# A change to a kernel

A Trainium2 kernel in Tile for eight cores. Each change is traced through the code before it is run; then its result is given, and at the end why.

## The inputs

From the reference program:

~~~python
D_MODEL = 1024
BATCH = 1
SEQ = 512
DEPTH = 1
N_META = 16
ATTN_HEADS = 4
ATTN_HEAD_DIM = 64
ATTN_VALUE_DIM = 2 * ATTN_HEAD_DIM
ATTN_WIDTH = ATTN_HEADS * ATTN_VALUE_DIM
CONV_WIDTH = D_MODEL - ATTN_WIDTH
CONV_K = 3
MIX_WIDTH = ATTN_WIDTH + CONV_WIDTH
IN_PROJ_WIDTH = 3 * ATTN_WIDTH + 3 * CONV_WIDTH
N_EXPERTS = 16
EC_CAPACITY_FACTOR = 2
D_FF_EXPERT = 2 * D_MODEL
ROPE_THETA = 10000.0
Q_BLOCK = 128
NORM_EPS = 1e-6
kernel_name = "hymba_diffattn_shortconv_ec_moe"
_drawn_inputs = setup_float32
def setup_float32(seed: int = 0) -> dict:
    key = jax.random.key(0)
    ks = jax.random.split(key, 20)
    f32 = jnp.float32
    nrm = lambda k, shape, s: jax.random.normal(k, shape, f32) * s
    gain = lambda k, shape: 1.0 + 0.02 * jax.random.normal(k, shape, f32)
    return {
        "x": nrm(ks[0], (BATCH, SEQ, D_MODEL), 1.0),
        "meta_tokens": nrm(ks[1], (N_META, D_MODEL), 1.0),
        "mix_norm_g": gain(ks[2], (DEPTH, D_MODEL)),
        "w_in": nrm(ks[3], (DEPTH, D_MODEL, IN_PROJ_WIDTH), D_MODEL ** -0.5),
        "conv_w": nrm(ks[4], (DEPTH, CONV_K, CONV_WIDTH), CONV_K ** -0.5),
        "lambda_q1": nrm(ks[5], (DEPTH, ATTN_HEAD_DIM), 0.1),
        "lambda_k1": nrm(ks[6], (DEPTH, ATTN_HEAD_DIM), 0.1),
        "lambda_q2": nrm(ks[7], (DEPTH, ATTN_HEAD_DIM), 0.1),
        "lambda_k2": nrm(ks[8], (DEPTH, ATTN_HEAD_DIM), 0.1),
        "attn_subln_g": gain(ks[9], (DEPTH, ATTN_VALUE_DIM)),
        "w_out": nrm(ks[10], (DEPTH, MIX_WIDTH, D_MODEL), MIX_WIDTH ** -0.5),
        "ffn_norm_g": gain(ks[11], (DEPTH, D_MODEL)),
        "w_router": nrm(ks[12], (DEPTH, D_MODEL, N_EXPERTS), D_MODEL ** -0.5),
        "w_gate": nrm(ks[13], (DEPTH, N_EXPERTS, D_MODEL, D_FF_EXPERT), D_MODEL ** -0.5),
        "w_up": nrm(ks[14], (DEPTH, N_EXPERTS, D_MODEL, D_FF_EXPERT), D_MODEL ** -0.5),
        "w_down": nrm(ks[15], (DEPTH, N_EXPERTS, D_FF_EXPERT, D_MODEL), D_FF_EXPERT ** -0.5),
        "final_norm_g": gain(ks[16], (D_MODEL,)),
    }
def setup_float32(seed=0):
    import zlib
    import numpy as np
    out = dict(_drawn_inputs(seed))
    spreads = {}
    factors = {'lambda_q1': 8.0,
     'lambda_k2': 2.9,
     'attn_subln_g': 5.13,
     'ffn_norm_g': 4.893,
     'final_norm_g': 2.848}
    for name, (base, spread) in spreads.items():
        noise = np.random.default_rng([zlib.crc32(name.encode()), seed]).standard_normal(out[name].shape)
        drawn = base * np.exp(spread * noise) if base else spread * noise
        out[name] = __import__('jax').numpy.asarray(drawn.astype(out[name].dtype))
    for name, factor in factors.items():
        out[name] = (out[name] * factor).astype(out[name].dtype)
    return out
def setup_inputs():
    return {k: jnp.asarray(v).astype(jnp.bfloat16) for k, v in setup_float32(0).items()}
~~~

## The kernel

This version passes the check below. Parts that the changes do not touch are left out, as marked.

~~~python
import contextlib
import ml_dtypes
import numpy as np
import concourse.bass as bass
from concourse import mybir
from concourse.libnrt import PhysicalAddress, get_dma_mask_from_physical, logical_to_physical_core_id
BF = mybir.dt.bfloat16
F16 = mybir.dt.float16
F32 = mybir.dt.float32
ALU = mybir.AluOpType
ACT = mybir.ActivationFunctionType
AX = mybir.AxisListType
GROUPS = [list(range(8))]
L = 528
CAP = 66
OWN = 64
OT = 80
D = 1024
KT = 8
TILES = [(16, 128), (144, 128), (272, 128), (400, 128), (0, 16)]
HALVES = [(0, 272), (272, 256)]
TINY = 1.5e-38
RING = 14
def input_shard_spec():
    ax = ("core_a", "core_b", "hbm")
    return {
        "w_gate": (None, ax, None, None),
        "w_up": (None, ax, None, None),
        "w_down": (None, ax, None, None),
    }
# ... lines 31 to 46 left out
def kernel(tc, ins, outs):
    nc = tc.nc
    V, S, G, T, SP = nc.vector, nc.scalar, nc.gpsimd, nc.tensor, nc.sync
# ... lines 50 to 60 left out
    iota_d = nc.inline_tensor(np.tile(np.arange(CAP), (128, 1)).astype(bf), name="iota_tab")
    def sync_dep(a, b):
        tc.add_manual_dep(
            a.ins, b.ins.name,
            mybir.DependencyInfo(mybir.DependencyClass.Sync, mybir.DependencyReason.DATA),
            reason="pace",
        )
    with contextlib.ExitStack() as es:
        cp = es.enter_context(tc.sbuf_pool(name="const", bufs=1))
        ring = es.enter_context(tc.sbuf_pool(name="ring", bufs=RING))
        sp = es.enter_context(tc.sbuf_pool(name="work", bufs=1))
# ... lines 72 to 77 left out
        def big(name, dt=F32, shape=(128, 2, 512)):
            return ps2.tile(list(shape), dt, name=name, tag="big")
        def acc(name, dt=F32, shape=(128, 2, 512)):
            return psa.tile(list(shape), dt, name=name, tag="acc")
        def small(name, shape, dt=F32):
            return ps1.tile(list(shape), dt, name=name, tag="small")
        class Slab:
            def __init__(self, pool, nbytes, name, tag):
                self.ap = pool.tile([128, nbytes // 4], F32, name=name, tag=tag)[:]
                self.pos = 0
            def take(self, shape, dt=F32):
                size = 4 if dt == F32 else 2
                n = int(np.prod(shape[1:])) * size
                w = self.ap[0:shape[0], self.pos // 4:(self.pos + n + 3) // 4]
                self.pos += (n + 3) // 4 * 4
                assert self.pos <= self.ap.shape[1] * 4, (self.pos, self.ap.shape)
                w = w if dt == F32 else w.bitcast(dt)
                w = w[:, 0:n // size]
                if len(shape) == 2:
                    return w
                lab = "abcd"[:len(shape) - 1]
                kw = {ch: v for ch, v in zip(lab, shape[1:])}
                return w.rearrange("p (" + " ".join(lab) + ") -> p " + " ".join(lab), **kw)
        def rtile(name, shape, dt=F32):
            return Slab(rq, 2112, name, "rq").take(shape, dt)
        def fslab(name):
            return Slab(ring, 8192, name, "ring")
        F0, F1, F2, F3, F4, F5, F6 = [fslab(f"F{i}") for i in range(7)]
        T1 = Slab(sp, 16896, "T1a", "T1")
        T2 = Slab(sp, 16384, "T2a", "T2")
        T3 = Slab(sp, 18432, "T3a", "T3")
        T4 = Slab(sp, 10560, "T4a", "T4")
        ms = contextlib.ExitStack()
        ET = mybir.EngineType
        ms.enter_context(tc.manual_schedule(engines={ET.PE, ET.Activation, ET.DVE, ET.Pool, ET.SP}))
        xown = sp.tile([128, KT, OT], BF, name="xown")
        xt = T3.take([128, 5, D], BF)
        wqk = F0.take([128, KT, 2, 64], BF)
        wv = F1.take([128, KT, 128], BF)
# ... lines 117 to 119 left out
        ident = cp.tile([128, 128], BF, name="ident")
        gmix = cp.tile([8, 128], BF, name="gmix")
        grow = cp.tile([32, 128], BF, name="grow")
        lamv = cp.tile([1, 4, 64], BF, name="lamv")
        eselT = cp.tile([32, 2, 128], F16, name="eselT")
        gfr = cp.tile([1, D], BF, name="gfr")
        onesr = cp.tile([1, OWN], BF, name="onesr")
        epsT = cp.tile([128, 512], BF, name="epsT")
        iotaT = cp.tile([128, CAP], BF, name="iotaT")
        warm = cp.tile([1, 8], F32, name="warm")
        ss = sp.tile([128, 5], F32, name="ss")
        dm = cp.tile([128, 512], BF, name="dm")
        V.memset(dm[:], 0.0)
        V.memset(warm[:], 0.0)
        V.memset(ss[:], 1.0)
        V.memset(grow[:], 0.0)
        S.dma_start(out=ident[:], in_=id_d[:, :])
        S.dma_start(out=gmix[:], in_=ins["mix_norm_g"].rearrange("o (k p) -> (o k) p", p=128))
        S.dma_start(out=xt[0:16, 4, :], in_=meta[:, :])
        S.activation(warm[:], warm[:], ACT.Exp)
        for i in range(4):
            SP.dma_start(out=xt[:, i, :], in_=x[128 * i:128 * i + 128, :])
        pid = nc.sync.partition_id()
        gid = nc.gpsimd.partition_id()
        def wcol(dst, off, n, mul):
            SP.dma_start(out=dst, in_=w_in[:, bass.ds(mul + off, n)].rearrange("(k p) f -> p k f", p=128))
# ... lines 146 to 150 left out
        for b in (2, 0, 1):
            wcol(wx[:, :, b, :], 1536 + 512 * b, 64, pid * 64)
        wo_a = T3.take([128, 4, D], BF)
        wo_c = T2.take([128, 8, D], BF)
        wo = ins["w_out"][0]
# ... lines 156 to 162 left out
        def paced(dst, src):
            d = SP.dma_start(out=dst, in_=src)
            depth = 4 if len(prev) < 2 + 4 * RING else 8
            if len(prev) > depth:
                sync_dep(d, prev[-depth])
            prev.append(d)
        extra = {}
        def load(j):
            e, w = divmod(j, 12)
            if j in (14, 16):
                tag = "T1" if j == 14 else "T3"
                extra[0] = Slab(sp, 16896 if j == 14 else 18432, f"W{j}", tag)
            t = extra[0] if 14 <= j < 18 else Slab(ring, 8192, f"W{j}", "ring")
            if w < 8:
                for nm in ("w_gate", "w_up"):
                    p = gu[nm, e, w] = t.take([128, KT, 256], BF)
                    for hf in range(2):
                        yield
                        paced(p[:, 4 * hf:4 * hf + 4, :],
                              ins[nm][0, e][512 * hf:512 * hf + 512, 256 * w:256 * w + 256].rearrange("(k p) f -> p k f", p=128))
            else:
                q = w - 8
                p = wdt[e, q] = t.take([128, 16, 256], BF)
# ... lines 186 to 189 left out
        def stream():
            for j in range(24):
                yield from load(j)
            while True:
                yield
        pieces = stream()
        next(pieces)
        loaded = [0]
        def load_to(n):
            while loaded[0] < min(int(4 * n), 96):
                next(pieces)
                loaded[0] += 1
        wr16 = rtile("wr16", [16, 64, 16], BF)
        smalls = [
# ... lines 204 to 207 left out
            (iotaT[:], iota_d[:, :]),
            (gfr[:], ins["final_norm_g"][None, :]),
        ]
        for i, (dst, src) in enumerate(smalls):
            load_to((i + 1) / 2)
            SP.dma_start(out=dst, in_=src)
        load_to(RING - 7)
        def zero_bank(ap, m, n):
            T.matmul(ap, zz[:, 0:m], zz[:, 0:n], start=True, stop=False)
        zz = cp.tile([1, 512], BF, name="zz")
        neghalf = cp.tile([128, 8], F32, name="neghalf")
        onesf = cp.tile([128, 128], F32, name="onesf")
        onesb = cp.tile([128, 1], BF, name="onesb")
        Kc = cp.tile([128, 4], F32, name="Kc")
        identf = cp.tile([128, 128], F32, name="identf")
        identh = cp.tile([128, 128], F16, name="identh")
        G.memset(neghalf[:], -0.5)
        G.memset(onesb[:], 1.0)
        for i in range(4):
            G.memset(Kc[:, i:i + 1], 511.0 - 128.0 * i)
        V.memset(zz[:], 0.0)
        V.memset(onesr[:], 1.0)
        V.memset(onesf[:], 1.0)
        wqh = F1.take([128, KT, 128], F16)
# ... lines 232 to 255 left out
        def dummy(t, n, w=512):
            for _ in range(n):
                T.matmul(t[:, 0, 0:w], dm[:, 0:128], dm[:, 0:w], start=True, stop=True)
        dacc = acc("dacc")
        dummy(dacc, 6)
        junk = rtile("junk", [128, D], BF)
        xT = T1.take([128, KT, L], BF)
        rstd = sp.tile([128, 5], F32, name="rstd")
        gm = cp.tile([128, KT], F32, name="gm")
        g1 = cp.tile([128, KT], F32, name="g1")
        g2 = cp.tile([128, KT], F32, name="g2")
# ... lines 267 to 272 left out
        def row_rstd(c):
            G.tensor_scalar(rstd[:, c], ss[:, c], 1.0 / D, 1e-6, op0=ALU.mult, op1=ALU.add)
            G.tensor_tensor(rstd[:, c], rstd[:, c], neghalf[:, c], op=ALU.pow)
        def table_rows(t):
            for n in (32, 64):
                G.tensor_copy(t[n:2 * n], t[0:n])
        gps = big("gps", BF, (128, 8))
        for i in (0, 1, 2, 4, 3):
# ... lines 281 to 287 left out
            if i == 0:
                V.tensor_copy(gm[:], gps[:, 0:8])
            else:
                gsplit.pop(0)()
            S.activation(junk[:n, :], xt[:n, i, :], ACT.Square, accum_out=ss[:n, i:i + 1])
# ... lines 293 to 297 left out
        def qk_split(k):
            src = wqk[:, k].rearrange("p t (h j) -> p t h j", h=2)
            V.tensor_scalar(wqh[:, k].rearrange("p (h t j) -> p t h j", h=2, t=2), src, g1[:, k:k + 1], None, op0=ALU.mult)
            S.activation(wql[:, k].rearrange("p (h t j) -> p t h j", h=2, t=2), src, ACT.Copy, scale=g2[:, k:k + 1])
        for k in range(KT):
            qk_split(k)
        V.tensor_copy(identf[:], ident[:])
        def proj1(dst, hb, w, first, last):
            h0, hn_ = HALVES[hb]
            for k in range(KT):
                T.matmul(dst(hb), w[:, k, :], xT[:, k, h0:h0 + hn_], start=(first and k == 0), stop=(last and k == KT - 1))
        Rps = big("Rps")
        qkp = big("qkp")
        qkd = lambda hb: qkp[:, hb, 0:HALVES[hb][1]]
        proj1(qkd, 0, wqh, True, False)
        proj1(qkd, 1, wqh, True, False)
        for i in (4, 0, 1, 2, 3):
            t0, n = TILES[i]
            hb, c0 = (0, t0) if t0 < 272 else (1, t0 - 272)
            T.matmul(Rps[:, hb, c0:c0 + n], rstd[:n, i:i + 1].to_broadcast([n, 128]), identf[:n, :n], start=True, stop=True)
        proj1(qkd, 0, wql, False, True)
        proj1(qkd, 1, wql, False, True)
        for k in range(KT):
            V.tensor_scalar(wvh[:, k], wv[:, k], g1[:, k:k + 1], None, op0=ALU.mult)
# ... lines 322 to 325 left out
        for hb, (h0, hn_) in enumerate(HALVES):
            hs = slice(h0, h0 + hn_)
            S.copy(Rb[:, hs], Rps[:, hb, 0:hn_])
            G.tensor_tensor(sinR[:, hs], Rb[:, hs], sinT[:, hs], op=ALU.mult)
            V.tensor_tensor(cosR[:, hs], Rps[:, hb, 0:hn_], cosT[:, hs], op=ALU.mult)
# ... lines 331 to 334 left out
        for hb, (h0, hn_) in enumerate(HALVES):
# ... lines 336 to 339 left out
            V.tensor_tensor(t2[64:128, 0:hn_], qkp[0:64, hb, 0:hn_], sinR[64:128, hs], op=ALU.mult)
            V.tensor_tensor(t1[:, 0:hn_], t1[:, 0:hn_], t2[:, 0:hn_], op=ALU.add)
            S.copy(qhi[:, hs], t1[:, 0:hn_])
            for b in (0, 64):
                S.copy(ksh[b:b + 32, hs], t1[b + 32:b + 64, 0:hn_])
        for k in range(KT):
            V.tensor_scalar(wcc[:, k, 0:64], wx[:, k, 2, :], g1[:, k:k + 1], None, op0=ALU.mult)
# ... lines 347 to 349 left out
        mx = sp.tile([128, 5], BF, name="mx")
        def vproj(i):
            t0, n = TILES[i]
            m = 0
            for w in (wvh, wvl):
                for k in range(KT):
                    T.matmul(vps[:n, vsl[i], :], xT[:, k, t0:t0 + n], w[:, k, :], start=(m == 0), stop=(m == 15))
                    m += 1
        def maxpass(i):
            t0, n = TILES[i]
            sps = big("sps")
            for hv in range(2):
                T.matmul(sps[:n, hv, 0:264], qhi[:, t0:t0 + n], ksh[:, 264 * hv:264 * hv + 264], start=True, stop=True)
            V.reduce_max(mx[:n, i:i + 1], sps[:n, :, 0:264], axis=AX.XY)
        for i in range(4):
# ... lines 365 to 373 left out
        ccd = lambda hb: ccps[hb][:, 0:HALVES[hb][1]]
        proj1(ccd, 0, wcc, True, True)
        maxpass(2)
        proj1(ccd, 1, wcc, True, True)
        for i, (t0, n) in enumerate(TILES):
            V.scalar_tensor_tensor(vl[:n, i, :], vps[:n, vsl[i], :], rstd[:n, i:i + 1], vh[:n, i, 0:128], op0=ALU.mult, op1=ALU.subtract)
# ... lines 380 to 382 left out
        xbd = lambda hb: xbp[:, hb, 0:HALVES[hb][1]]
        proj1(xbd, 0, wch, True, False)
        for hb, (h0, hn_) in enumerate(HALVES):
            hs = slice(h0, h0 + hn_)
# ... lines 387 to 389 left out
        G.tensor_tensor(R2, Rb[0:64, :], Rb[0:64, :], op=ALU.mult)
        proj1(xbd, 0, wcl, False, True)
        mrow = big("mrow")
        for i, (t0, n) in enumerate(TILES):
            hb, c0 = (0, t0) if t0 < 272 else (1, t0 - 272)
            T.matmul(mrow[0:1, hb, c0:c0 + n], mx[:n, i:i + 1], ident[:n, :n], start=True, stop=True)
        for hb, (h0, hn_) in enumerate(HALVES):
            V.tensor_scalar(qhi[32:33, h0:h0 + hn_], mrow[0:1, hb, 0:hn_], -1.0 / 256, None, op0=ALU.mult)
        proj1(xbd, 1, wch, True, False)
        for hb, (h0, hn_) in enumerate(HALVES):
            hs = slice(h0, h0 + hn_)
            S.copy(cv[:, hs], ccps[hb][64:128, 0:hn_])
        G.tensor_copy(xown[:, :, 0:64], xT[:, :, bass.ds(gid * 64 + 16, 64)])
        G.tensor_copy(xown[:, :, 64:80], xT[:, :, 0:16])
# ... lines 404 to 407 left out
        def oac(i):
            return oA[:, i, :] if i < 3 else oB[:, i - 3, :]
        def scores(i):
            t0, n = TILES[i]
            sps = big("sps")
            for hv in range(2):
                cs = slice(264 * hv, 264 * hv + 264)
                T.matmul(sps[:n, hv, 0:264], ksh[:, t0:t0 + n], qlo[:, cs], start=True, stop=False)
                T.matmul(sps[:n, hv, 0:264], ksh[:, t0:t0 + n], qhi[:, cs], start=False, stop=False)
                T.matmul(sps[:n, hv, 0:264], klsh[:, t0:t0 + n], qhi[:, cs], start=False, stop=True)
            pfs[i] = rtile("pf", [128, L])
            two = lambda t: t.rearrange("p (a b) -> p a b", a=2)
            S.activation(two(ph[:n, i, :]), sps[:n, :, 0:264], ACT.Exp, scale=0.125)
            S.activation(two(pfs[i])[:n], sps[:n, :, 0:264], ACT.Exp, scale=0.125)
        pfs = {}
        def pl_sub(i):
            n = TILES[i][1]
            V.tensor_tensor(pl[:n, i, :], pfs[i][:n, :], ph[:n, i, :], op=ALU.subtract)
        def pv(i):
            t0, n = TILES[i]
            for grp in (((0, 1, 2), (4, 3)) if i == 4 else ((0, 1, 2, 4, 3),)):
                for qi in grp:
                    q0, qn = TILES[qi]
                    o = oac(qi)
                    qs = slice(q0, q0 + qn)
                    T.matmul(o[:qn], ph[:n, i, qs], vh[:n, i, :], start=False, stop=False)
                    T.matmul(o[:qn, 0:128], ph[:n, i, qs], vl[:n, i, :], start=False, stop=False)
                for qi in grp:
                    q0, qn = TILES[qi]
                    o = oac(qi)
                    qs = slice(q0, q0 + qn)
                    T.matmul(o[:qn], pl[:n, i, qs], vh[:n, i, :], start=False, stop=(i == 4 and qi in (2, 3)))
        def cc_evac(hb):
            h0, hn_ = HALVES[hb]
            hs = slice(h0, h0 + hn_)
            V.tensor_tensor(ccs[:, hs], ccps[hb][0:64, 0:hn_], cv[:, hs], op=ALU.add)
            G.tensor_tensor(ccs[:, hs], ccs[:, hs], R2[:, hs], op=ALU.mult)
        def u_evac(hb):
            h0, hn_ = HALVES[hb]
            hs = slice(h0, h0 + hn_)
            V.tensor_tensor(up[:, 1 + h0:1 + h0 + hn_], xbp[0:64, hb, 0:hn_], ccs[:, hs], op=ALU.mult)
        cc_evac(0)
        cc_evac(1)
        scores(0)
        proj1(xbd, 1, wcl, False, True)
        gps2 = small("gps2", [128, 32], BF)
        T.transpose(gps2[:, 0:32], grow[:, :], ident[0:32, 0:32])
        gcol = cp.tile([128, 32], F32, name="gcol")
# ... lines 456 to 461 left out
        oB = small("oB", [128, 2, 129])
        zero_bank(oA[:].rearrange("p a b -> p (a b)"), 128, 387)
        zero_bank(oB[:].rearrange("p a b -> p (a b)"), 128, 258)
        pv(0)
        V.tensor_scalar(cv, up[:, 0:L], gcol[0:64, 17:18], None, op0=ALU.mult)
        V.scalar_tensor_tensor(cv, up[:, 1:L + 1], gcol[0:64, 18:19], cv, op0=ALU.mult, op1=ALU.add)
        pl_sub(1)
        scores(2)
        V.scalar_tensor_tensor(cv, up[:, 2:L + 2], gcol[0:64, 19:20], cv, op0=ALU.mult, op1=ALU.add)
        V.tensor_tensor(cv, cv, Rb[0:64, :], op=ALU.mult)
        pv(1)
        wrg = cp.tile([128, KT, 16], F32, name="wrg")
        for i in (2, 3):
            G.tensor_copy(epsT[:, 128 * i:128 * i + 128], epsT[:, 128:256])
        lprod = cp.tile([1, 2, 64], F32, name="lprod")
# ... lines 477 to 479 left out
        lsum = cp.tile([1, 2], F32, name="lsum")
        V.reduce_sum(lsum[:], lprod[:], axis=AX.X)
        lexp = cp.tile([1, 2], F32, name="lexp")
        S.activation(lexp[:], lsum[:], ACT.Exp)
        nlam1 = cp.tile([1, 1], F32, name="nlam1")
        nlam = cp.tile([OT, 1], F32, name="nlam")
# ... lines 486 to 491 left out
        cvm = ccs[:, 0:16].unsqueeze(1).to_broadcast([64, 8, 16])
        S.copy(chl[0:64, :, 0:64], cvx)
        S.copy(chl[0:64, :, 64:80], cvm)
        V.scalar_tensor_tensor(nlam1[:], lexp[:, 1:2], -0.2, lexp[:, 0:1], op0=ALU.add, op1=ALU.subtract)
        pv(2)
        pl_sub(3)
# ... lines 498 to 503 left out
        lps = big("lps", F32, (OT, 1))
        T.matmul(lps[:], onesf[0:1, 0:OT], nlam1[:], start=True, stop=True)
        wrp = big("wrp", F32, (128, 16, KT))
        for e in range(16):
            for h in range(2):
                T.matmul(wrp[64 * h:64 * h + 64, e, :], wr16[:, :, e], ident[0:16, h:16:2], start=True, stop=True)
        T1 = Slab(sp, 16896, "T1b", "T1")
        orx = T1.take([OT, 8, 128])
        crx = T1.take([128, 8, OT], F16)
        rc = sp.tile([128, 5], F32, name="rc")
        om = Slab(rq, 2112, "om", "rq").take([OT, 128])
        with tc.collective(replica_groups=GROUPS, shared_outs=[crx, orx], sems=3) as cc:
            i1 = cc.remote_dma_broadcast_einops(crx, chl, remote_sem=cc.sems[0], rearrange="R p S f -> S p R f")
            cc.wait_inc(cc.sems[0], i1, acquire=[crx])
            def o_evac(i, h, eng):
                o = oac(i)[64 * h:64 * h + 64, 0:128]
                if eng is V:
                    V.tensor_scalar(osb[0:64, 2 * i + h, :], o, rc[64 * h:64 * h + 64, i:i + 1], None, op0=ALU.mult)
                else:
                    S.activation(osb[0:64, 2 * i + h, :], o, ACT.Copy, scale=rc[64 * h:64 * h + 64, i:i + 1])
            for i in (0, 1, 2):
                n = TILES[i][1]
                V.reciprocal(rc[:n, i:i + 1], oac(i)[:n, 128:129])
            for i, h, eng in ((0, 0, V), (0, 1, S), (1, 0, V), (1, 1, S)):
                o_evac(i, h, eng)
            for i in (4, 3):
                n = TILES[i][1]
                V.reciprocal(rc[:n, i:i + 1], oac(i)[:n, 128:129])
            S.activation(om[64:80], oac(4)[0:16, 0:128], ACT.Copy, scale=rc[0:16, 4:5])
            for i, h, eng in ((2, 0, V), (2, 1, V), (3, 0, S), (3, 1, V)):
# ... lines 534 to 541 left out
        hps = [small(f"hps{b}", [128, 4 * OT]) for b in range(2)]
        hpv = lambda dc: hps[dc // 4][:, OT * (dc % 4):OT * (dc % 4) + OT]
        for b in range(2):
            zero_bank(hps[b][:], 128, 4 * OT)
        for dc in range(KT):
            ds = slice(128 * dc, 128 * dc + 128)
            for r in range(8):
                T.matmul(hpv(dc), wo_c[:, r, ds], crx[:, r, :], start=False, stop=False)
        dbig = acc("dbig")
        dummy(dbig, 1)
# ... lines 552 to 555 left out
        oss = sp.tile([OT, 4], F32, name="oss")
        junk2 = rtile("junk2", [128, D], BF)
        hnF = Slab(sp, 16384, "T2b", "T2").take([128, 4, D], F16)
        oneh = rtile("oneh", [128, 2, 4, CAP], F16)
        for a in (0, 2):
            V.scalar_tensor_tensor(od[:, a:a + 2], ov[:, a:a + 2, 1, :], nlam[:, 0:1], ov[:, a:a + 2, 0, :], op0=ALU.mult, op1=ALU.add)
            for h in (a, a + 1):
                if a == 0:
                    S.activation(junk2[:OT, 128 * h:128 * h + 128], od[:, h, :], ACT.Square, accum_out=oss[:, h:h + 1])
                else:
                    V.scalar_tensor_tensor(junk2[:OT, 128 * h:128 * h + 128], od[:, h, :], 1.0, od[:, h, :], op0=ALU.mult, op1=ALU.mult, accum_out=oss[:, h:h + 1])
        for a in (0, 2):
            oa = oss[:, a:a + 2]
            V.tensor_scalar(oa, oa, 1.0 / 128 / 0.64, 1e-6 / 0.64, op0=ALU.mult, op1=ALU.add)
            G.tensor_tensor(oa, oa, neghalf[:OT, 0:2], op=ALU.pow)
        otps = {}
        for a in (0, 2):
# ... lines 573 to 575 left out
            for h in range(2):
                T.transpose(otp[:, h, :], od[:, a + h, :], identf[:OT, :OT])
            if a == 0:
                dummy(dbig, 1)
        for a in (0, 2):
# ... lines 581 to 583 left out
            if a == 0:
                dummy(dbig, 1)
            for dc in range(KT):
                ds = slice(128 * dc, 128 * dc + 128)
                for w in (oh, ol):
                    for h in (a, a + 1):
                        T.matmul(hpv(dc), wo_a[:, h, ds], w[:, h, :], start=False, stop=(w is ol and h == 3 and dc in (3, 7)))
        afl = sp.tile([32, L], F16, name="afl")
        afx = afl[:, 16:L].rearrange("q (g r p) -> q g r p", g=4, r=8)
        e2 = contextlib.ExitStack()
        cc = e2.enter_context(tc.collective(replica_groups=GROUPS, shared_outs=[afx, hnF], sems=2))
        h2T = sp.tile([128, KT, OT], F32, name="h2T")
# ... lines 596 to 598 left out
        for b0, b1 in ((0, 4), (4, 6), (6, 8)):
            c0 = OT * (b0 % 4)
            V.tensor_tensor(h2T[:, b0:b1, :], hps[b0 // 4][:, c0:c0 + OT * (b1 - b0)].rearrange("p (a f) -> p a f", f=OT), xown[:, b0:b1, :], op=ALU.add)
            S.activation(h2q[:, b0:b1, :], h2T[:, b0:b1, :], ACT.Square)
        h2s = sp.tile([128, 2, OT], F32, name="h2s")
        lmx = sp.tile([OT, 1], F32, name="lmx")
        lgm = sp.tile([OT, 16], F32, name="lgm")
        for b in range(2):
            V.reduce_sum(h2s[:, b, :], h2q[:, 4 * b:4 * b + 4, :].rearrange("p a f -> p f a"), axis=AX.X)
        for dc in range(KT):
            T.matmul(lg[:, 0:16], h2T[:, dc, :], wrg[:, dc, :], start=(dc == 0), stop=(dc == KT - 1))
        for b in range(2):
            T.matmul(ssp[:, 0:1], h2s[:, b, :], onesf[:, 0:1], start=(b == 0), stop=(b == 1))
        V.reduce_max(lmx[:], lg[:, 0:16], axis=AX.X)
        htp = big("htp")
        for dc in range(KT):
            T.transpose(htp[:OWN, dc // 4, 128 * (dc % 4):128 * (dc % 4) + 128], h2T[:, dc, 0:OWN], identf[:])
        dummy(dbig, 4)
        hr = sp.tile([OT, 1], F32, name="hr")
        V.tensor_scalar(hr[:], ssp[:, 0:1], 1.0 / D, 1e-6, op0=ALU.mult, op1=ALU.add)
        G.tensor_tensor(hr[:], hr[:], neghalf[:OT, 0:1], op=ALU.pow)
        V.tensor_scalar(lgm[:], lg[:, 0:16], lmx[:, 0:1], None, op0=ALU.subtract)
        aex = sp.tile([OT, 16], F32, name="aex")
        asum = sp.tile([OT, 1], F32, name="asum")
        S.activation(aex[:], lgm[:], ACT.Exp, scale=hr[:], accum_out=asum[:])
        arc = sp.tile([OT, 1], F32, name="arc")
        V.reciprocal(arc[:], asum[:])
        arcs = sp.tile([OT, 1], F32, name="arcs")
        a2 = sp.tile([OT, 2, 16], F16, name="a2")
# ... lines 628 to 632 left out
        afT = sp.tile([32, OWN], F16, name="afT")
        V.tensor_copy(afT[:], afp[:, 0:OWN])
        V.tensor_copy(afl[:, 0:16], afp[:, OWN:OT])
        load_to(18)
        hn = rtile("hn", [OWN, D], F16)
        for b in range(2):
            S.activation(hn[:, 512 * b:512 * b + 512], htp[:OWN, b, :], ACT.Copy, scale=hr[:OWN])
        h2N = sp.tile([OWN, D], F32, name="h2N")
        S.copy(h2N[:], htp[:OWN].rearrange("p a b -> p (a b)"))
        S.activation(warm[:], warm[:], ACT.Silu)
        xg = []
        def gather(e, gps_):
            for dc in range(KT):
                for g in range(4):
                    T.matmul(
                        gps_[dc // 4][:, CAP * (dc % 4):CAP * (dc % 4) + CAP], hnF[:, g, 128 * dc:128 * dc + 128],
                        oneh[:, e, g, :], start=(g == 0), stop=(g == 3),
                    )
        def gather_evac(e, gps_):
            xge = sp.tile([128, KT, CAP], BF, name=f"xg{e}")
            for b in range(2):
                V.tensor_tensor(
                    xge[:, 4 * b:4 * b + 4, :], gps_[b].rearrange("p (a f) -> p a f", a=4),
                    gcol[:, 8 + 4 * b:12 + 4 * b].unsqueeze(2).to_broadcast([128, 4, CAP]), op=ALU.mult,
                )
            xg.append(xge)
        hTs = []
        one = small
        def gate_up(e, fb):
            gp = one("gup", [128, 4, CAP])
            for q, nm in enumerate(("w_gate", "w_up")):
                for c in range(2):
                    for k in range(KT):
                        T.matmul(gp[:, 2 * q + c, :], gu[nm, e, fb][:, k, 128 * c:128 * c + 128], xg[e][:, k, :], start=(k == 0), stop=(k == KT - 1))
            sg = rp.tile([128, 2, CAP], F32, name="sg")
            S.activation(sg[:], gp[:, 0:2, :], ACT.Silu)
            V.tensor_tensor(hTs[e][:, 2 * fb:2 * fb + 2, :], gp[:, 2:4, :], sg[:], op=ALU.mult)
        DM = (9, 2, 2, 1, 0, 2, 2)
        with e2:
# ... lines 672 to 680 left out
            for i in range(4):
                T.matmul(cpa[:, i, :], afl[:, 16 + 128 * i:144 + 128 * i], eselT[:, :, 0], start=True, stop=True)
            for j in range(2):
                T.matmul(cps[:, 8 + 16 * j:24 + 16 * j], eselT[:, j, :], afl[:, 0:16], start=True, stop=True)
            rpss = [big("rps0", F32, (128, 512)), small("rps1", [128, 512])]
            for j in range(2):
                T.matmul(rpss[j][:], eselT[:, j, :], afl[:, 16:L], start=True, stop=True)
            acm = sp.tile([128, 40], F32, name="acm")
            V.tensor_copy(acm[:], cps[:])
# ... lines 690 to 693 left out
            kcm = sp.tile([128, 2, 4], F32, name="kcm")
# ... lines 695 to 698 left out
            rs = sp.tile([128, 2, 4], F32, name="rs")
            rsh = sp.tile([128, 2, 4], F16, name="rsh")
            rkb = sp.tile([128, 2, 4], BF, name="rkb")
            def rank_cmp(j, i):
                w = 512 - 128 * i
                V.scalar_tensor_tensor(
                    cmp_[:, j, i, 0:w], rpss[j][:, 128 * i:512], acol[:, i, j:j + 1], epsT[:, 0:w],
                    op0=ALU.subtract, op1=ALU.is_lt, accum_out=rs[:, j, i:i + 1],
                )
            def rank_add(j, i):
                for g in range(i + 1, 4):
                    c0 = 128 * (g - i)
                    T.matmul(rkps[j][:, g:g + 1], cmp_[:, j, i, c0:c0 + 128], onesb[:], start=False, stop=False)
            def rank_sum(j):
                T.matmul(rkps[j], identh[:], rsh[:, j, :], start=False, stop=True)
                V.tensor_copy(rkb[:, j, :], rkps[j])
                V.tensor_tensor(
                    oneh[:, j], iotaT[:, 0:CAP].unsqueeze(1).to_broadcast([128, 4, CAP]),
                    rkb[:, j, :].unsqueeze(2).to_broadcast([128, 4, CAP]), op=ALU.is_equal,
                )
            rkps = [rkt[:, 0, 4 * j:4 * j + 4] for j in range(2)]
            zero_bank(rkps[0], 128, 4)
            xg0p = [big(f"xg0p{b}", F32, (128, 4 * CAP))[:] for b in range(2)]
            dummy(dacc2, DM[1])
            for i in range(4):
                rank_cmp(0, i)
                rank_add(0, i)
                if i < 3:
                    dummy(dacc2, DM[2 + i])
            V.reduce_sum(kcm[:, 0], mcm[:, 0], axis=AX.X)
            V.tensor_tensor(rsh[:, 0, :], kcm[:, 0], rs[:, 0, :], op=ALU.subtract)
            rank_sum(0)
            dummy(dacc2, DM[5])
            gather(0, xg0p)
            for i in range(3):
                rank_cmp(1, i)
            dummy(dacc2, DM[6])
            gather_evac(0, xg0p)
            rank_cmp(1, 3)
            V.reduce_sum(kcm[:, 1], mcm[:, 1], axis=AX.X)
            V.tensor_tensor(rsh[:, 1, :], kcm[:, 1], rs[:, 1, :], op=ALU.subtract)
            hTs.append(rtile("hT0", [128, 16, CAP], BF))
            gate_up(0, 0)
            gate_up(0, 1)
            zero_bank(rkps[1], 128, 4)
            for i in range(3):
                rank_add(1, i)
            rank_sum(1)
        acs.close()
        psm = es.enter_context(tc.psum_pool(name="psm", bufs=2))
        psn = es.enter_context(tc.psum_pool(name="psn", bufs=1))
        def bank(tag, shape, dt=F32, name=None):
            return psn.tile(list(shape), dt, name=name or tag, tag=tag)
        def one(name, shape, dt=F32):
            return psm.tile(list(shape), dt, name=name, tag="one")
        T4 = Slab(sp, 10560, "T4c", "T4")
        sT = T4.take([128, 2, 4, 128], F16)
        yS = [T4.take([128, D], BF) for _ in range(2)]
        jk = T4.take([OWN, 512], BF)
        rslab = Slab(ring, 8192, "rv", "ring")
        cslab = Slab(ring, 8192, "cs", "ring")
        sc = cslab.take([128, 2, 4, CAP], F16)
        E = cslab.take([128, 4, OWN], BF)
        T3 = Slab(sp, 18432, "T3h", "T3")
        hA = T3.take([OWN, 768])
        hG = T3.take([OWN, 768])
        cq = sp.tile([OWN, 3], F32, name="cq")
        cols = sp.tile([OWN, 1], F32, name="cols")
        fr = sp.tile([OWN, 1], F32, name="fr")
        for j in range(2):
            G.tensor_tensor(sc[:, j], oneh[:, j], acol[:, :, j].unsqueeze(2).to_broadcast([128, 4, CAP]), op=ALU.mult)
        G.memset(E, 0.0)
        eye = sp.tile([128, 16], F32, name="eye")
        V.reduce_sum(eye[:], ident[:].rearrange("q (r p) -> q p r", p=16), axis=AX.X)
        for g in range(4):
            G.tensor_copy(E[:, g, 16 * g:16 * g + 16], eye[:])
        yTs = {}
        G.memset(sT[64:128], 0.0)
        for t in yS:
            G.memset(t[64:128, :], 0.0)
        def down(e, q):
            yT = yTs[e, q] = rp.tile([128, 2, CAP], BF, name="yT")
            ytp = one("ytp", [128, 2, CAP])
            for dc in range(2):
                for fc in range(16):
                    T.matmul(ytp[:, dc, :], wdt[e, q][:, fc, 128 * dc:128 * dc + 128], hTs[e][:, fc, :], start=(fc == 0), stop=(fc == 15))
            V.tensor_copy(yT[:], ytp[:])
        def rows(e, q):
            ytr = bank("ytr", (CAP, 256), BF)
            for dc in range(2):
                T.transpose(ytr[:, 128 * dc:128 * dc + 128], yTs[e, q][:, dc, :], ident[:])
            V.tensor_copy(yS[e][0:CAP, 256 * q:256 * q + 256], ytr[:])
        rv = {}
        ct = {}
        def scatter(q, gs=range(4)):
            if gs[0] == 0:
                ct[q] = [bank(t, (128, 2, 256)) for t in (("ctA", "ctB") if q < 3 else ("ctC", "cm2", "ctB"))]
            for g in gs:
                o = ct[q][g // 2][:, g % 2, :] if q < 3 else ct[q][max(0, g - 1)][:, g if g < 2 else 0, :]
                for e in range(2):
                    T.matmul(o, sT[:, e, g, :], yS[e][:, 256 * q:256 * q + 256], start=(e == 0), stop=(e == 1))
        def send(q):
            cs = csb[q % 2]
            def put(g0, g1, sem):
                i1 = cc.remote_dma_broadcast_einops(rv[q][:, g0:g1], cs[:, g0:g1], remote_sem=cc.sems[sem], rearrange="R (S p) g f -> S (R p) g f")
                cc.wait_inc(cc.sems[sem], i1, acquire=[rv[q][:, g0:g1]])
            V.tensor_scalar(cs[:, 0:2, :], ct[q][0][:], 1.0 / 1024, None, op0=ALU.mult)
            if q < 3:
                S.activation(cs[:, 2:4, :], ct[q][1][:], ACT.Copy, scale=1.0 / 1024)
                put(0, 4, q)
            else:
                put(0, 2, 3)
                for g in (2, 3):
                    S.activation(cs[:, g, :], ct[q][g - 1][:, 0, :], ACT.Copy, scale=1.0 / 1024)
                put(2, 4, 4)
        cm = {}
        def reduce(q):
            for g in range(4):
                T.matmul(cm[q], E[:, g, :], rv[q][:, g, :], start=(g == 0 and q < 3), stop=(g == 3))
        def free(n):
            load_to(RING + 6 + max(0, n - 2))
        xg1p = [bank(f"ct{b}", (128, 4 * CAP)) for b in "AB"]
        for fb in range(2, 4):
            gate_up(0, fb)
        gather(1, [t[:] for t in xg1p])
        gather_evac(1, [t[:] for t in xg1p])
        for q in range(4):
            rv[q] = rslab.take([128, 4, 256], BF)
        csb = [cslab.take([128, 4, 256], BF) for _ in range(2)]
        fall = Slab(sp, 16384, "T2c", "T2").take([OWN, 8, D], BF)
        G.memset(fall, 0.0)
        with tc.collective(replica_groups=GROUPS, shared_outs=[*rv.values(), fall], sems=9) as cc:
            for fb in range(4, 8):
                gate_up(0, fb)
                free(fb + 1)
            for q in range(4):
                down(0, q)
                free(9 + q)
                if q == 1:
                    stp = [bank(f"ct{b}", (CAP, 4, 128), F16) for b in "AB"]
                    for j in range(2):
                        for g in range(4):
                            T.transpose(stp[j][:, g, :], sc[:, j, g, :], identh[:])
                        (V.tensor_copy, S.copy)[j](sT[0:CAP, j], stp[j][:])
                if q:
                    rows(0, q - 1)
            hTs.append(rtile("hT1", [128, 16, CAP], BF))
            for fb in range(8):
                gate_up(1, fb)
                free(13 + fb)
                if fb == 0:
                    rows(0, 3)
            down(1, 0)
            down(1, 1)
            rows(1, 0)
            scatter(0)
            send(0)
            rows(1, 1)
            down(1, 2)
            scatter(1)
            send(1)
            rows(1, 2)
            yl = [one(f"yl{dc}", [128, CAP]) for dc in range(2)]
            for c in range(4):
                for dc in range(2):
                    for fc in range(4 * c, 4 * c + 4):
                        T.matmul(yl[dc][:], wdt[1, 3][:, fc, 128 * dc:128 * dc + 128], hTs[1][:, fc, :], start=(fc == 0), stop=(fc == 15))
            yT = yTs[1, 3] = rp.tile([128, 2, CAP], BF, name="yT")
            V.tensor_copy(yT[:, 0, :], yl[0][:])
            S.copy(yT[:, 1, :], yl[1][:])
            scatter(2, (0, 1))
            rows(1, 3)
            scatter(2, (2, 3))
            scatter(3)
            send(2)
            send(3)
            cm01 = bank("cm01", (OWN, 512))
            cm2 = bank("ctA", (OWN, 256), F32, "cmq2")
            cm.update({0: cm01[:, 0:256], 1: cm01[:, 256:512], 2: cm2[:]})
            cm3 = bank("ytr", (OWN, 256), F32, "cm3")
            cm[3] = cm3[:]
            zero_bank(cm3[:], OWN, 256)
            S.copy(cm3[:], h2N[:, 768:1024])
            gfp = [one("gfp", [OWN, 512]) for _ in range(2)]
            for b in range(2):
                T.matmul(gfp[b][:], onesr[:], gfr[:, 512 * b:512 * b + 512], start=True, stop=True)
            gf3 = sp.tile([OWN, 256], F32, name="gf3")
            S.copy(gf3[:], gfp[1][:, 256:512])
            reduce(0)
            reduce(1)
            reduce(2)
            V.tensor_tensor(hA[:, 0:512], cm01[:], h2N[:, 0:512], op=ALU.add)
            S.activation(jk, hA[:, 0:512], ACT.Square, scale=1.0 / 32, accum_out=cq[:, 0:1])
            V.tensor_tensor(hA[:, 512:768], cm2[:], h2N[:, 512:768], op=ALU.add)
            S.activation(jk[:, 0:256], hA[:, 512:768], ACT.Square, scale=1.0 / 32, accum_out=cq[:, 1:2])
            V.tensor_tensor(hG[:, 0:512], hA[:, 0:512], gfp[0][:], op=ALU.mult)
            V.tensor_scalar(cols[:], cq[:, 0:1], cq[:, 1:2], 1e-6, op0=ALU.add, op1=ALU.add)
            V.tensor_tensor(hG[:, 512:768], hA[:, 512:768], gfp[1][:, 0:256], op=ALU.mult)
            reduce(3)
            S.activation(jk[:, 256:512], cm3[:], ACT.Square, scale=1.0 / 32, accum_out=cq[:, 2:3])
            G.tensor_tensor(fr[:], cq[:, 2:3], cols[:], op=ALU.add)
            G.tensor_tensor(fr[:], fr[:], neghalf[:OWN, 0:1], op=ALU.pow)
            fo = rtile("fo", [OWN, D], BF)
            o2 = out[0].rearrange("(r p) d -> p r d", p=OWN)
            S.activation(fo[:, 0:512], hG[:, 0:512], ACT.Copy, scale=fr[:, 0:1])
            V.scalar_tensor_tensor(fo[:, 768:1024], cm3[:], fr[:, 0:1], gf3[:], op0=ALU.mult, op1=ALU.mult)
            V.tensor_scalar(fo[:, 512:768], hG[:, 512:768], fr[:, 0:1], None, op0=ALU.mult)
            order = (3, 2, 0, 1)
            for arm in tc.SwitchCoreId([ET.Pool], n=256):
                first = arm.logical - arm.logical % 8
                dst = logical_to_physical_core_id(first, arm.node_id_4, trn_type="TRN2")
                pa = PhysicalAddress.from_phys(dst)
                legal = get_dma_mask_from_physical(arm.pa.phys, dst)
                senders = [logical_to_physical_core_id(first + r, arm.node_id_4, trn_type="TRN2") for r in range(8)]
                total = sum(get_dma_mask_from_physical(p, dst).bit_count() for p in senders)
                for i, q in enumerate(order):
                    qs = slice(256 * q, 256 * q + 256)
                    cc.remote_dma(
                        fall[:, arm.logical % 8, qs], fo[:, qs], remote_sem=cc.sems[5 + i], pid=pa.pnc, routing_id=pa.rid,
                        dma_engine_mask=legal,
                    )
                if arm.logical == first:
                    for i, q in enumerate(order):
                        cc.wait_inc(cc.sems[5 + i], total, acquire=[fall[:, :, 256 * q:256 * q + 256]])
        ms.close()
        for i, q in enumerate(order):
            qs = slice(256 * q, 256 * q + 256)
            (SP, S)[i % 2].dma_start(out=o2[:, :, qs], in_=fall[:, :, qs])
~~~

## The check

Each version is built for the chip and then run in the instruction-level simulator with its race detector on. The run must end, and the outputs must be finite and agree with the reference within bounds. A version can fail by a data race, a semaphore race, a deadlock, NaN or inf, wrong values, a read of memory that it has not written, or a refusal by the build. The simulator fills memory that was never written with NaN and refuses most reads of bytes that still belong to an earlier tile. Tile gives a tile its slot at its first write; tiles of one tag take their slots in the order in which the code first writes them, while other ready work may be reordered; a deadlock over slots is found when the kernel is built.

## Change 1, to the kernel above

~~~diff
--- before.py
+++ after.py
@@ -762,6 +762,7 @@
         T3 = Slab(sp, 18432, "T3h", "T3")
         hA = T3.take([OWN, 768])
         hG = T3.take([OWN, 768])
+        gf = cslab.take([OWN, D], BF)
         cq = sp.tile([OWN, 3], F32, name="cq")
         cols = sp.tile([OWN, 1], F32, name="cols")
         fr = sp.tile([OWN, 1], F32, name="fr")
@@ -790,13 +791,15 @@
             V.tensor_copy(yS[e][0:CAP, 256 * q:256 * q + 256], ytr[:])
         rv = {}
         ct = {}
-        def scatter(q, gs=range(4)):
-            if gs[0] == 0:
-                ct[q] = [bank(t, (128, 2, 256)) for t in (("ctA", "ctB") if q < 3 else ("ctC", "cm2", "ctB"))]
+        def scatter(q):
+            ct[q] = [bank(t, (128, 2, 256)) for t in ("ctA", "ctB")]
+            for g in range(4):
+                for e in range(2):
+                    T.matmul(ct[q][g // 2][:, g % 2, :], sT[:, e, g, :], yS[e][:, 256 * q:256 * q + 256], start=(e == 0), stop=(e == 1))
+        def scatter3(e, gs):
             for g in gs:
-                o = ct[q][g // 2][:, g % 2, :] if q < 3 else ct[q][max(0, g - 1)][:, g if g < 2 else 0, :]
-                for e in range(2):
-                    T.matmul(o, sT[:, e, g, :], yS[e][:, 256 * q:256 * q + 256], start=(e == 0), stop=(e == 1))
+                o = ct[3][max(0, g - 1)][:, g if g < 2 else 0, :]
+                T.matmul(o, sT[:, e, g, :], yS[e][:, 768:1024], start=(e == 0 and g != 1), stop=(e == 1 and g != 0))
         def send(q):
             cs = csb[q % 2]
             def put(g0, g1, sem):
@@ -842,66 +845,68 @@
                         (V.tensor_copy, S.copy)[j](sT[0:CAP, j], stp[j][:])
                 if q:
                     rows(0, q - 1)
+                if q == 2:
+                    for b in range(2):
+                        gfp = one("gfp", [OWN, 512])
+                        T.matmul(gfp[:], onesr[:], gfr[:, 512 * b:512 * b + 512], start=True, stop=True)
+                        S.copy(gf[:, 512 * b:512 * b + 512], gfp[:])
             hTs.append(rtile("hT1", [128, 16, CAP], BF))
             for fb in range(8):
                 gate_up(1, fb)
                 free(13 + fb)
                 if fb == 0:
                     rows(0, 3)
-            down(1, 0)
-            down(1, 1)
-            rows(1, 0)
-            scatter(0)
-            send(0)
-            rows(1, 1)
+            S.activation(warm[:], warm[:], ACT.Sqrt)
+            for q in range(2):
+                down(1, q)
+                rows(1, q)
+                scatter(q)
+                send(q)
             down(1, 2)
-            scatter(1)
-            send(1)
-            rows(1, 2)
-            yl = [one(f"yl{dc}", [128, CAP]) for dc in range(2)]
-            for c in range(4):
+            yl = [one("yl0", [128, CAP]), bank("cm01", (128, CAP), F32, "yl1")]
+            def last(c):
                 for dc in range(2):
                     for fc in range(4 * c, 4 * c + 4):
                         T.matmul(yl[dc][:], wdt[1, 3][:, fc, 128 * dc:128 * dc + 128], hTs[1][:, fc, :], start=(fc == 0), stop=(fc == 15))
+            last(0)
+            rows(1, 2)
+            last(1)
+            scatter(2)
+            send(2)
+            last(2)
+            last(3)
             yT = yTs[1, 3] = rp.tile([128, 2, CAP], BF, name="yT")
             V.tensor_copy(yT[:, 0, :], yl[0][:])
             S.copy(yT[:, 1, :], yl[1][:])
-            scatter(2, (0, 1))
+            ct[3] = [bank("ctC", (128, 2, 256)), bank("cm2", (128, 1, 256)), one("ct3", [128, 1, 256])]
+            scatter3(0, (0, 1))
             rows(1, 3)
-            scatter(2, (2, 3))
-            scatter(3)
-            send(2)
+            scatter3(0, (2, 3))
+            scatter3(1, range(4))
             send(3)
             cm01 = bank("cm01", (OWN, 512))
             cm2 = bank("ctA", (OWN, 256), F32, "cmq2")
-            cm.update({0: cm01[:, 0:256], 1: cm01[:, 256:512], 2: cm2[:]})
             cm3 = bank("ytr", (OWN, 256), F32, "cm3")
-            cm[3] = cm3[:]
-            zero_bank(cm3[:], OWN, 256)
-            S.copy(cm3[:], h2N[:, 768:1024])
-            gfp = [one("gfp", [OWN, 512]) for _ in range(2)]
-            for b in range(2):
-                T.matmul(gfp[b][:], onesr[:], gfr[:, 512 * b:512 * b + 512], start=True, stop=True)
-            gf3 = sp.tile([OWN, 256], F32, name="gf3")
-            S.copy(gf3[:], gfp[1][:, 256:512])
+            cm.update({0: cm01[:, 0:256], 1: cm01[:, 256:512], 2: cm2[:], 3: cm3[:]})
             reduce(0)
             reduce(1)
+            T.matmul(cm3[:], identf[:OWN, :OWN], h2N[:, 768:1024], start=True, stop=False)
             reduce(2)
+            reduce(3)
             V.tensor_tensor(hA[:, 0:512], cm01[:], h2N[:, 0:512], op=ALU.add)
             S.activation(jk, hA[:, 0:512], ACT.Square, scale=1.0 / 32, accum_out=cq[:, 0:1])
             V.tensor_tensor(hA[:, 512:768], cm2[:], h2N[:, 512:768], op=ALU.add)
             S.activation(jk[:, 0:256], hA[:, 512:768], ACT.Square, scale=1.0 / 32, accum_out=cq[:, 1:2])
-            V.tensor_tensor(hG[:, 0:512], hA[:, 0:512], gfp[0][:], op=ALU.mult)
+            V.tensor_tensor(hG[:, 0:512], hA[:, 0:512], gf[:, 0:512], op=ALU.mult)
             V.tensor_scalar(cols[:], cq[:, 0:1], cq[:, 1:2], 1e-6, op0=ALU.add, op1=ALU.add)
-            V.tensor_tensor(hG[:, 512:768], hA[:, 512:768], gfp[1][:, 0:256], op=ALU.mult)
-            reduce(3)
+            V.tensor_tensor(hG[:, 512:768], hA[:, 512:768], gf[:, 512:768], op=ALU.mult)
             S.activation(jk[:, 256:512], cm3[:], ACT.Square, scale=1.0 / 32, accum_out=cq[:, 2:3])
-            G.tensor_tensor(fr[:], cq[:, 2:3], cols[:], op=ALU.add)
-            G.tensor_tensor(fr[:], fr[:], neghalf[:OWN, 0:1], op=ALU.pow)
+            S.activation(fr[:], cq[:, 2:3], ACT.Sqrt, bias=cols[:, 0:1])
+            V.reciprocal(fr[:], fr[:])
             fo = rtile("fo", [OWN, D], BF)
             o2 = out[0].rearrange("(r p) d -> p r d", p=OWN)
             S.activation(fo[:, 0:512], hG[:, 0:512], ACT.Copy, scale=fr[:, 0:1])
-            V.scalar_tensor_tensor(fo[:, 768:1024], cm3[:], fr[:, 0:1], gf3[:], op0=ALU.mult, op1=ALU.mult)
+            V.scalar_tensor_tensor(fo[:, 768:1024], cm3[:], fr[:, 0:1], gf[:, 768:1024], op0=ALU.mult, op1=ALU.mult)
             V.tensor_scalar(fo[:, 512:768], hG[:, 512:768], fr[:, 0:1], None, op0=ALU.mult)
             order = (3, 2, 0, 1)
             for arm in tc.SwitchCoreId([ET.Pool], n=256):
~~~

### Trace

1. The hunks in order.
   - Hunk 1 adds `gf = cslab.take([OWN, D], BF)`. It touches the ring slab "cs" and moves the `csb` offsets.
   - Hunk 2 limits `scatter` to quarters 0 to 2 on tags ctA/ctB. It adds `scatter3(e, gs)` for quarter 3, with its own start/stop flags.
   - Hunk 3a moves the `gfp` broadcast into the first expert's `down` loop at `q == 2` and copies it to `gf`.
   - Hunk 3b adds a Sqrt on `warm` and pairs down/rows/scatter/send for q = 0, 1.
   - Hunk 3c puts `yl[1]` in bank tag "cm01", splits the last down into `last(0..3)`, and moves `rows(1, 2)`, `scatter(2)` and `send(2)` between the parts.
   - Hunk 3d makes `ct[3]` from ctC, cm2 and a "one" tile.
   - Hunk 3e replaces the `cm3` seed (zero_bank plus `S.copy`) with a matmul, and moves `reduce(3)` earlier.
   - Hunk 3f reads `gf` instead of `gfp`/`gf3`, and computes `fr` by Sqrt and reciprocal instead of the Pool pow.

2. Does `cslab` still hold everything? `sc` is 2·4·66·2 = 1056 bytes, `E` 4·64·2 = 512, `gf` 1024·2 = 2048, and two `csb` are 2·2048 = 4096. The total is 7712 against 8192, so the assert in `take` holds. The `csb` starts become 3616 and 5664, both even. `gf` occupies 1568 to 3616, disjoint from its neighbours. The slab already lived until the last `reduce` through `E`. The last W loads come in `free` during expert 0 (20 + n − 2 ≥ 24 at n = 6), so a slightly longer life holds up no later ring tile.

3. PSUM count: psm has two banks, and psn has tags ctA, ctB, ctC, cm2, cm01 and ytr with one bank each. The total is 8, and no tag is added. `cm2` shrinks to (128, 1, 256), and its users index `[:, 0, :]` only.

4. The flags of `scatter3`, run by hand.
   - e=0, g=0: ct[3][0][:,0], start True, stop False. M is 128, so it clears the bits of bank ctC on all quadrants.
   - e=0, g=1: ct[3][0][:,1], start False. Its 256 columns have clear bits, so it overwrites. The Trainium skill's PSUM page gives this idiom: first_mm only on the first matmul issued in a bank, with later groups on disjoint columns.
   - e=0, g=2: ct[3][1][:,0], start True. g=3: ct[3][2][:,0], start True. These are two other banks.
   - e=1, g=0: adds, stop False. g=1: adds, stop True, the last write in ctC. g=2 and g=3: add, stop True.

   Had g=1 started, g=0's bits would have been cleared before its e=1 matmul; the `g != 1` term prevents that. The index `max(0, g - 1)` gives 0, 0, 1, 2, matching three tiles.

5. Are the operands of `scatter3` written? Pass e=0 reads `yS[0][:, 768:1024]`, written by `rows(0, 3)` at `fb == 0`. Pass e=1 reads `yS[1][:, 768:1024]`, written by `rows(1, 3)`, which stands before `scatter3(1, range(4))`. The pad rows are zeroed by the `G.memset(t[64:128, :], 0.0)` lines. `send(3)` reads ct[3][0] as (128, 2, 256) and ct[3][1], ct[3][2] at `[:, 0, :]`, so the shapes agree.

6. Slots of tag "one" (two), in first-write order at the tail: ytp(1,1) = a, ytp(1,2) = b, yl0 = a, ct3 = b. yl0 needs the vector copy of ytp(1,1), which is issued inside `down(1, 1)`. ct3 needs the copy of ytp(1,2), issued inside `down(1, 2)`. yl0 itself is read before `ct3` is written, and nothing of this tag follows. At `q == 2`: ytp(0,1) = b, ytp(0,2) = a, gfp = b, gfp = a, then ytp(0,3) = b after `S.copy(gf[:, 0:512], gfp[:])`. Each holder's reader precedes the next claimant in code order, so no slot cycle forms.

7. Can the split accumulation in `yl` be disturbed? yl0 sits in a "one" bank and yl1 in cm01. Between `last(0)` and `last(3)` come `rows(1, 2)` into ytr and `scatter(2)` into ctA/ctB. These are different banks, so no other first_mm clears their bits. Start is only at fc = 0 in `last(0)`, stop only at fc = 15 in `last(3)`. The reads `V.tensor_copy(yT[:, 0, :], yl[0][:])` and `S.copy(yT[:, 1, :], yl[1][:])` come after. The later `cm01 = bank("cm01", (OWN, 512))` is first written by `reduce(0)`, after that copy frees it. The tag cm01 had no earlier tile than yl1.

8. Quarter order: in the loop q=0 runs down, rows, scatter, send, then q=1 the same. `scatter(1)` rewrites ctA/ctB after both reads in `send(0)`. `scatter(2)` follows `rows(1, 2)`, which writes `yS[1][:, 512:768]`, and follows the reads in `send(1)`. `cm2` takes ctA after `send(2)`. The number of `yT` tiles alive at once falls compared with the earlier order, which held (1,0) and (1,1) together.

9. Does the earlier `send(2)` race with `send(0)` over `csb[0]`? `V.tensor_scalar(cs[:, 0:2, :], ...)` overwrites the source of the first broadcast. That reuse existed already in the same sequence of sends 0, 1, 2, 3, and the dependency goes by access to the source. Only the waiting time changes. Semaphore indices 0, 1, 2, 3, 4 and 5 to 8 keep one broadcast or quarter each under `sems=9`, with no second increment source. All cores run the sends in one order, and each send precedes the wait for it, so no cross-core cycle appears.

10. Moved `gf`: `gfr` is loaded among the smalls and `onesr` set to 1.0 at the start. The product 1.0 × bf16 is exact in fp32, and copying it to BF loses nothing. Columns 0:512 and 512:1024 are both written, and the later reads are 0:512, 512:768 and 768:1024. They are vector inputs beside `hA` or `cm3`, all starting at partition 0, so the mixed-quadrant hazard does not arise. Only one input, `cm3`, is in PSUM in the final `scalar_tensor_tensor`.

11. The new seed: `T.matmul(cm3[:], identf[:OWN, :OWN], h2N[:, 768:1024], start=True, stop=False)`. Both operands are F32 in SBUF, K = 64, output 64 × 256 F32, under a bank. `identf` is written by `V.tensor_copy(identf[:], ident[:])`, and `h2N` by `S.copy(h2N[:], ...)`. The first_mm clears the bits of the ytr bank, whatever they are, and sets its own. `reduce(2)` goes to ctA in between. `reduce(3)` has start False at g = 0 and therefore adds, with stop at g = 3. The skill's PSUM page recommends exactly an identity matmul for a nonzero seed. The ytr bank is free after the vector copy in `rows(1, 3)`.

12. Can PE block on `reduce(3)` while something it needs waits on PE? It needs `rv[3]`, whose sends depend only on `send(3)`, already issued. The vector adds on cm01 and cm2 wait on `reduce(0..2)`, which come before. No cycle closes.

13. Numbers of `fr`: the squares use scale 1/32, so `cq` sums to the mean square over 1024. `cols` = cq0 + cq1 + 1e-6, and Sqrt(cq2 + cols) followed by reciprocal equals the old power of −0.5. The argument is positive. The bias is a [64, 1] F32 SBUF operand written on the vector engine. `fr` passes ACT to DVE to ACT with tracked dependencies. The skill's ScalarE page measures sqrt error at up to 58 ULP over [1,2), negligible beside bf16 output. The printed updates of `warm` are Exp(0) = 1 and Silu(1) ≈ 0.73, so its Sqrt is finite. The last Silu of `gate_up(1, 7)` precedes it, and Copy and Square need no other anchor.

14. Weighing: no count, flag or slot was found wrong. The riskiest new access is g=1 of `scatter3`, a start-False write into a shared bank, closed by `start=(e == 0 and g != 1)` with g=0 issued first. Next is yl1 in cm01, closed by `S.copy(yT[:, 1, :], yl[1][:])` before `reduce(0)`. Residual risk lies in the builder's handling of an F32 seed with BF accumulation. The forecast is a pass.

Verdict before the run: it passes the check (chance of passing: 87 in 100).

### Result

The version passed the check.

## Why change 1 passed

A near version deadlocked:

~~~text
concourse.bass_interp.DeadlockException: Deadlock detected!
Tile T3h_1352 (needed by I-1781, InstTensorCopy from kernel.py::852) is waiting for a slot of tag 'T3' of pool 'work' (bufs=1); all of that tag's slots are held by W16_1130.
Tile ytp_1786 (needed by I-1787, InstMatmult from kernel.py::785) is waiting for a slot of tag 'one' of pool 'psm' (bufs=2); all of that tag's slots are held by gfp_1779, gfp_1782.
If the tiles on a line above must be live at the same time, raise bufs= for their tag or give some of them another tag.
Core 0, ins I-1784, InstTensorCopy from kernel.py::852 deadlocked waiting for instruction I-1781, InstTensorCopy from kernel.py::852 to start in instruction I-1784
[cut]
~~~

From that version to this one:

~~~diff
--- before.py
+++ after.py
@@ -763,5 +763,5 @@
         hA = T3.take([OWN, 768])
         hG = T3.take([OWN, 768])
-        gf = T3.take([OWN, D])
+        gf = cslab.take([OWN, D], BF)
         cq = sp.tile([OWN, 3], F32, name="cq")
         cols = sp.tile([OWN, 1], F32, name="cols")
~~~

`gf` is first written at `q == 2` of the expert-0 `down` loop, so the slab under it must obtain a slot without later PE work. Here that slab is `cslab`. Its slot is claimed by `sc[:, j]`, and `T.transpose(stp[j][:, g, :], sc[:, j, g, :], identh[:])` already reads it at `q == 1`, so `S.copy(gf[:, 512 * b:512 * b + 512], gfp[:])` needs no new slot. The bytes fit: 1056 + 512 + 2048 + 4096 = 7712 of 8192.

The near version's only difference is `T3.take([OWN, D])`. That copy then became the first write of `T3h`, whose single slot W16 held. `divmod(16, 12)` and `divmod(17, 12)` give expert 1, w = 4 and 5, so W16 is freed only after `gate_up(1, 5)`. The message closes the ring: I-1781 waits for T3; gfp_1779 and gfp_1782 wait for their copies; `ytp` at I-1787 (likely `down(0, 3)`) waits for a "one" slot; PE stands there, before `gate_up(1, 5)`. I-1784 waits for I-1781 to start.

With `gf` elsewhere, `T3h` is first written by the `hA` addition, after every `gate_up`. The rule, a slot at first write, is Tile's stated behaviour; the holders come from the message.

On a chip. No chip run of this version is shown, and a pass in the simulator leaves that open.

The trace in hindsight. Step 2 decided it in part: it summed `cslab` correctly and noted that the slab is long-lived, but did not ask whether its slot is held by `q == 2`.

Step 6 is false in its inference: "Each holder's reader precedes the next claimant in code order, so no slot cycle forms". The same order holds in the near version, which deadlocked; the reader's destination also needs a slot. The conclusion is true here because `sc` already claimed the slab.

Step 14 ranks `scatter3` g=1 riskiest; the near run shows the place of `gf` was. The pass settles the doubt over the F32 seed in the build and simulator. Step 13's "Copy and Square need no other anchor" is a guess for Square. Step 8 stands without the unprinted depth of `rp`: it only compares with the earlier order, which passed, and `down(0, q)` before `rows(0, q - 1)` already keeps two `yT` tiles alive.

To carry over. When a PSUM evacuation moves earlier, check that its destination slab can get its slot then, and that the slot's holder is not freed by matmuls queued behind the PSUM tiles being evacuated.
